# A change to a kernel

A Trainium2 kernel in raw Bass. Each change is traced through the code before it is run; then its result is given, and at the end why.

## The inputs

From the reference program:

~~~python
D_MODEL = 2048
BATCH = 1
SEQ = 1024
DEPTH = 1
DEC_BATCH = 8
DEC_SEQ = 16
PAST_LEN = 1024
CHUNK = 64
WINDOW = 128
WIN_CHUNKS = WINDOW // CHUNK
ATT_WIDTH = D_MODEL // 2
GLA_WIDTH = D_MODEL - ATT_WIDTH
HEAD_DIM = 64
N_HEADS = ATT_WIDTH // HEAD_DIM
N_KV = 4
GQA_REP = N_HEADS // N_KV
N_GLA = 4
GLA_DV = GLA_WIDTH // N_GLA
GLA_DK = GLA_DV // 2
GLA_KW = N_GLA * GLA_DK
GATE_RANK = 16
GATE_TAU = 16.0
EPS = 1e-6
ATT_SCALE = HEAD_DIM ** -0.5
ATT_CACHE = min(WINDOW, PAST_LEN)
IN_SIZES = (ATT_WIDTH, N_KV * HEAD_DIM, N_KV * HEAD_DIM, ATT_WIDTH,
            GLA_KW, GLA_KW, GLA_WIDTH, GLA_WIDTH, GATE_RANK)
IN_TOTAL = sum(IN_SIZES)
SPLITS = tuple(int(s) for s in np.cumsum(IN_SIZES)[:-1])
kernel_name = "hymba_swa_sink_gla_streaming_step"
_drawn_inputs = setup_inputs
def setup_inputs(seed: int = 0) -> dict:
    key = jax.random.key(seed)
    ks = jax.random.split(key, 16)
    f32 = jnp.float32
    nrm = jax.random.normal
    return {
        "x_prompt": nrm(ks[0], (BATCH, SEQ, D_MODEL), f32),
        "x_sample": nrm(ks[1], (DEC_BATCH, DEC_SEQ, D_MODEL), f32),
        "cache_k": nrm(ks[2], (DEPTH, DEC_BATCH, ATT_CACHE, N_KV, HEAD_DIM), f32),
        "cache_v": nrm(ks[3], (DEPTH, DEC_BATCH, ATT_CACHE, N_KV, HEAD_DIM), f32),
        "state_gla": nrm(ks[4], (DEPTH, DEC_BATCH, N_GLA, GLA_DK, GLA_DV), f32) * 0.5,
        "norm_g": 1.0 + 0.02 * nrm(ks[5], (DEPTH, D_MODEL), f32),
        "w_in": nrm(ks[6], (DEPTH, D_MODEL, IN_TOTAL), f32) * D_MODEL ** -0.5,
        "w_gate_up": nrm(ks[7], (DEPTH, GATE_RANK, GLA_KW), f32) * GATE_RANK ** -0.5,
        "b_gate": 0.1 * nrm(ks[8], (DEPTH, GLA_KW), f32),
        "q_norm_g": 1.0 + 0.02 * nrm(ks[9], (DEPTH, HEAD_DIM), f32),
        "k_norm_g": 1.0 + 0.02 * nrm(ks[10], (DEPTH, HEAD_DIM), f32),
        "sinks": 0.5 * nrm(ks[11], (DEPTH, N_HEADS), f32),
        "gla_norm_g": 1.0 + 0.02 * nrm(ks[12], (DEPTH, GLA_DV), f32),
        "w_out": nrm(ks[13], (DEPTH, ATT_WIDTH + GLA_WIDTH, D_MODEL), f32) * (ATT_WIDTH + GLA_WIDTH) ** -0.5,
    }
def setup_inputs(seed=0):
    import zlib
    import numpy as np
    out = dict(_drawn_inputs(seed))
    spreads = {}
    factors = {'q_norm_g': 64.0, 'sinks': 64.0, 'gla_norm_g': 23.926}
    for name, (base, spread) in spreads.items():
        noise = np.random.default_rng([zlib.crc32(name.encode()), seed]).standard_normal(out[name].shape)
        drawn = base * np.exp(spread * noise) if base else spread * noise
        out[name] = __import__('jax').numpy.asarray(drawn.astype(out[name].dtype))
    for name, factor in factors.items():
        out[name] = (out[name] * factor).astype(out[name].dtype)
    return out
~~~

## The kernel

This version passes the check below. Parts that the changes do not touch are left out, as marked.

~~~python
from contextlib import ExitStack
import concourse.bass as bass
from concourse import mybir
P = 128
D_MODEL = 2048
SEQ = 1024
DEC_BATCH = 8
DEC_SEQ = 16
CACHE = 128
HEAD_DIM = 64
N_HEADS = 16
N_KV = 4
GQA = N_HEADS // N_KV
N_GLA = 4
DK = 128
# ... lines 16 to 20 left out
TOK = SEQ + DEC_BATCH * DEC_SEQ
NT = TOK // P
NTP = SEQ // P
KT = D_MODEL // P
TN = 384
NG = TOK // TN
PAD = P
Q0, K0, V0, GA0, GQ0, GK0, GV0, GG0, LR0 = 0, 1024, 1280, 1536, 2560, 3072, 3584, 4608, 5632
IN_TOTAL = LR0 + RANK
# ... lines 30 to 36 stand in the diff
DEC_LEVELS = (8, 4, 2, 1)
F32 = mybir.dt.float32
F32R = mybir.dt.float32r
# ... lines 40 to 42 left out
AX = mybir.AxisListType
ds = bass.ds
# ... lines 45 to 52 left out
def project_in(nc, sem, dram):
    (x_p, x_s, cache_k, cache_v, state, norm_g, w_in, w_up, b_gate, qg, kg, sinks, gla_g, consts, tables,
     win_kp, win_vp, gla_p, win_ks, win_vs, gla_s, h_t, o_t) = dram
    with ExitStack() as ctx:
        def sb(name, shape, dt=F32):
            return ctx.enter_context(nc.sbuf_tensor(name, shape, dt))
# ... lines 59 to 61 left out
        w_hi = sb("w_hi", [P, KT, P], F32R)
        w_lo = sb("w_lo", [P, KT, P], F32R)
        xn = sb("xn", [P, D_MODEL])
        work = sb("work", [P, 9216])
        consts_sb = sb("consts_sb", [P, C_MASK0])
        tables_sb = sb("tables_sb", [P, M_ALL], U8)
        w_up_sb = sb("w_up_sb", [RANK + 1, N_GLA * DK])
        lr = sb("lr", [RANK + 1, P])
        sink_row = sb("sink_row", [P, N_HEADS])
        sink_dec = sb("sink_dec", [P, 2])
# ... lines 72 to 78 stand in the diff
        x_buf = [work[:, 0:D_MODEL], raw[:, :]]
        g_row = work[:, D_MODEL:2 * D_MODEL]
        ss, var, rstd = small[:, 0:2], small[:, 2:3], small[:, 3:4]
        stage = [xn[:, TN * n:TN * n + TN] for n in range(3)]
        tmp_a = xn[:, 3 * TN:4 * TN]
        tmp_b = xn[:, 4 * TN:5 * TN]
        banks = [ctx.enter_context(nc.psum_tensor(f"p1_{i}", [P, 512], F32)) for i in range(8)]
        acc = banks[0:3]
        xt_bank = banks[3:7]
        ss_bank = banks[7]
        ub = banks[3:8]
# ... lines 90 to 99 left out
        s_mh = sem("s_mh")
        s_whi = sem("s_whi")
# ... lines 102 to 105 left out
        s_store = [sem(f"s_store{i}") for i in range(3)]
# ... lines 107 to 111 left out
        s_sig = sem("s_sig")
        s_schain = sem("s_schain")
        s_zero = sem("s_zero")
        s_zst = sem("s_zst")
        s_tab = sem("s_tab")
# ... lines 117 to 124 left out
        sa_mk = sem("sa_mk")
        sa_neg = sem("sa_neg")
        sa_o = sem("sa_o")
        sa_out = sem("sa_out")
# ... lines 129 to 132 left out
        sa_st = sem("sa_st")
        sa_t = sem("sa_t")
        sa_v = sem("sa_v")
# ... lines 136 to 143 stand in the diff
        sb_ks = sem("sb_ks")
        sb_kt = sem("sb_kt")
        sb_neg = sem("sb_neg")
        sb_new = sem("sb_new")
        sb_oc = sem("sb_oc")
        sb_pc = sem("sb_pc")
        sb_pr = sem("sb_pr")
        sb_pt = sem("sb_pt")
        sb_s = sem("sb_s")
        sb_w = sem("sb_w")
        sb_xc = sem("sb_xc")
        sb_xt = sem("sb_xt")
# ... lines 156 to 181 left out
        sl_o = sem("sl_o")
        sl_og = sem("sl_og")
# ... lines 184 to 190 stand in the diff
        sl_up = sem("sl_up")
        sl_v = sem("sl_v")
# ... lines 193 to 195 left out
        sl_zz = sem("sl_zz")
        block = ctx.enter_context(nc.Block())
# ... lines 198 to 204 stand in the diff
            sp.dma_start(consts_sb[:, :], consts[:, 0:C_MASK0]).then_inc(s_const, 16)
            sp.dma_start(g_row, norm_g[0:1, :].to_broadcast([P, D_MODEL])).then_inc(s_const, 16)
            for half in range(2):
                rows = slice(half * HEAD_DIM, half * HEAD_DIM + HEAD_DIM)
                sp.dma_start(gq_col[rows, 0:1], qg.rearrange("a d -> d a")).then_inc(s_const, 16)
                sp.dma_start(gq_col[rows, 1:2], kg.rearrange("a d -> d a")).then_inc(s_const, 16)
            def load_x(t, slot, src):
                sp.wait_ge(s_xn, t + 1)
                sp.dma_start(x_buf[slot], src).then_inc(s_x[slot], 16)
# ... lines 214 to 254 left out
            sp.wait_ge(s_zst, 16 * (GA0 - K0) // P)
            old = CACHE - DEC_SEQ
            sp.dma_start(win_ks[:, 0:old, :], cache_k[:, DEC_SEQ:CACHE, :]).then_inc(s_win, 16)
            sp.dma_start(win_vs[:, 0:old, :], cache_v[:, DEC_SEQ:CACHE, :]).then_inc(s_win, 16)
            sp.wait_ge(s_win, 32)
            for n in range(NG):
                sp.wait_ge(s_store[n], 16 * (N_ITEMS + 1))
        def wait_acc(eng, j, n):
            if n == NG - 1:
                eng.wait_ge(s_wfree, 4 * j + 8)
            else:
                eng.wait_ge(s_acc, 2 * j + (n + 1))
        def split(pool, j, n=P):
# ... lines 268 to 275 stand in the diff
        a_q = work[:, 0:1024].rearrange("p (c n) -> p c n", c=8)
        a_k = work[:, 1024:2048].rearrange("p (g n) -> p g n", g=N_KV)
# ... lines 278 to 285 left out
        def attend_pe(pe, t):
# ... lines 287 to 293 left out
            def scores(g):
                pe.wait_ge(sa_q, 16 * t + 16)
                pe.wait_ge(sa_k, 32 * t + 32)
                pe.wait_ge(sa_max, 16 * t + (4 * g + 1))
                for half in range(2):
                    rows = slice(half * HEAD_DIM, half * HEAD_DIM + HEAD_DIM)
                    for i in range(2):
                        mm = pe.matmul(bank_s[half][:, i * 256:i * 256 + 256],
                                       a_q[rows, 2 * g + i, :], a_k[rows, g, :], start=True, stop=True)
                    mm.then_inc(sa_s, 1)
            def turn(g):
                pe.wait_ge(sa_p, 16 * t + (4 * g + 4))
                pe.wait_ge(sa_pt, 8 * t + (2 * g + 1))
                pe.wait_ge(sa_vtok, t + 1)
                for kt in range(2):
                    for r in range(GQA):
                        mm = pe.transpose(bank_t[kt][:, r * P:r * P + P], a_p[:, r, kt * P:kt * P + P], ident)
                    mm.then_inc(sa_t, 1)
            def outputs(g):
                pe.wait_ge(sa_pt, 8 * t + (2 * g + 3))
                pe.wait_ge(sa_out, 4 * t + (g + 1))
                for kt in range(2):
                    mm = pe.matmul(bank_o[0:HEAD_DIM, :], a_vtok[:, kt, g * HEAD_DIM:g * HEAD_DIM + HEAD_DIM],
                                   a_pt[:, kt, :], start=(kt == 0), stop=(kt == 1))
                mm.then_inc(sa_o, 1)
# ... lines 319 to 324 left out
        class attend_act:
            def __init__(self, act):
                self.act = act
            def load(self, t):
# ... lines 329 to 331 left out
                for half in range(2):
                    act.dma_start(a_k[half * HEAD_DIM:half * HEAD_DIM + HEAD_DIM, :, :],
                                  h_t[K0:V0, ds(t * P, 2 * P)].rearrange("(g p) n -> p g n", p=HEAD_DIM))\
                       .then_inc(sa_k, 16)
                act.dma_start(a_v, h_t[V0:GA0, ds(t * P, 2 * P)].rearrange("(c p) n -> p c n", p=P))\
                   .then_inc(sa_v, 16)
# ... lines 338 to 349 stand in the diff
                act.wait_ge(sa_neg, 4 * t + (g + 1))
                act.activation(a_es, a_sk, ACT.Exp).then_inc(sa_e, 1)
                for r in range(GQA):
                    act.activation(a_p[:, r, :], a_p[:, r, :], ACT.Exp, bias=a_neg[:, r:r + 1],
                                   accum_out=a_sum[:, r:r + 1]).then_inc(sa_e, 1)
            def copy_probs(self, t, g):
                for kt in range(2):
                    self.act.wait_ge(sa_t, 8 * t + (2 * g + kt + 1))
                    self.act.activation(a_pt[:, kt, :], bank_t[kt][:, :], ACT.Copy).then_inc(sa_pt, 1)
# ... lines 359 to 366 left out
            def tile(self, t):
                def part_0():
                    self.act.wait_ge(sa_vtr, t + 1)
                    self.act.activation(a_vtok, bank_t[0][:, :].rearrange("p (k n) -> p k n", k=2), ACT.Copy)\
                        .then_inc(sa_vtok, 1)
                    self.exps(t, 0)
                    self.copy_probs(t, 0)
                    self.exps(t, 1)
                def part_1():
                    self.copy_out(t, 0)
                    self.copy_probs(t, 1)
                    self.exps(t, 2)
                    self.copy_out(t, 1)
                    self.copy_probs(t, 2)
                    self.exps(t, 3)
# ... lines 382 to 389 left out
            def __init__(self, dve):
                self.dve = dve
            def first(self):
                self.dve.sem_inc(sa_max, 1)
                self.dve.sem_inc(sa_mk, 1)
                self.dve.wait_ge(sa_mask, 16)
# ... lines 396 to 421 left out
                def part_0():
                    self.softmax(t, 0)
                    self.softmax(t, 1)
                def part_1():
                    self.softmax(t, 2)
                    self.softmax(t, 3)
# ... lines 428 to 432 left out
        l_q, l_k = work[:, 0:512], work[:, 512:1024]
# ... lines 434 to 449 left out
        def linear_stages(pe, t, dec=False):
# ... lines 451 to 458 left out
            def values():
                pe.wait_ge(sl_v, 16 * t + 16)
                pe.wait_ge(sl_on, 4 * t + 1)
                for c in range(8):
                    mm = pe.transpose(ub[1 + c // 4][:, (c % 4) * P:(c % 4) * P + P], l_v[:, c * P:c * P + P], ident)
# ... lines 464 to 470 stand in the diff
                    hs = slice(h * P, h * P + P)
                    mm = pe.matmul(ub[0][:, hs], l_k[:, hs], l_q[:, hs], start=True, stop=True)
                mm.then_inc(sl_dg, 1)
            def keys():
                pe.wait_ge(sl_zz, NZ * t + 2)
                pe.wait_ge(sl_og, 4 * t + 1)
                for h in range(N_GLA):
                    mm = pe.transpose(ub[3][:, h * P:h * P + P], l_z[0][:, h * P:h * P + P], ident)
                mm.then_inc(sl_kt, 1)
# ... lines 480 to 491 left out
            def outputs():
# ... lines 493 to 509 left out
            def turn():
                pe.wait_ge(sl_up, 4 * t + 5)
                for c in range(8):
                    if c % 2 == 0:
                        pe.wait_ge(sl_on, 4 * t + (c // 2 + 2))
                    mm = pe.transpose(ub[3 + c // 4][:, (c % 4) * P:(c % 4) * P + P], l_o[:, c * P:c * P + P], ident)
                    if c % 4 == 3:
                        mm.then_inc(sl_gt, 1)
            return logits, values, diagonal, keys, level, outputs, turn
        def linear_pe(pe, t):
            logits, values, diagonal, keys, level, outputs, turn = linear_stages(pe, t)
            stages = {2: lambda: (logits(), values()), 5: diagonal, 12: keys,
                      34: lambda: level(len(LEVELS) - 1), 38: outputs, 46: turn}
            for i in range(len(LEVELS) - 1):
                stages[13 + 3 * i] = lambda i=i: level(i)
            return stages
        class linear_act:
            def __init__(self, act):
                self.act = act
            def load(self, t):
                act = self.act
                cols = ds(t * P + PAD, P)
                act.dma_start(lr[0:RANK, :], h_t[LR0:IN_TOTAL, cols]).then_inc(sl_lr, 16)
                act.dma_start(four(l_q), h_t[GQ0:GK0, cols].rearrange("(c p) n -> p c n", p=P)).then_inc(sl_q, 16)
                act.dma_start(four(l_k), h_t[GK0:GV0, cols].rearrange("(c p) n -> p c n", p=P)).then_inc(sl_k, 16)
                act.dma_start(l_v.rearrange("p (c n) -> p c n", c=8),
# ... lines 536 to 542 stand in the diff
                act.dma_start(l_og[:, 0:2], consts[:, 0:2]).then_inc(sl_st, 16)
                self.load(0)
                act.sem_inc(sl_og, 1)
            def exp(self, t, i, out, in_, scale):
                self.act.activation(out, in_, ACT.Exp, scale=scale / TAU).then_inc(sl_ex, 1)
            def gates(self, t, dec=False):
                act = self.act
                act.wait_ge(sl_log, t + 1)
                act.activation(l_e[0], ub[0][:, :], ACT.Abs).then_inc(sl_a, 1)
                act.wait_ge(sl_a, 3 * t + 1)
                act.activation(l_e[0], l_e[0], ACT.Exp, scale=-1.0).then_inc(sl_a, 1)
# ... lines 554 to 565 left out
            def keys(self, t):
                self.act.wait_ge(sl_kt, t + 1)
                self.act.activation(l_ktok, ub[3][:, :], ACT.Copy).then_inc(sl_ktok, 1)
# ... lines 569 to 599 left out
            def tile(self, t):
                def part_0():
                    self.gates(t)
                    self.level(t, 0, LEVELS[0])
                    self.keys(t)
                    self.level(t, 1, LEVELS[1])
                def part_1():
                    for i in range(2, 6):
                        self.level(t, i, LEVELS[i])
# ... lines 609 to 614 left out
                return part_0, part_1, part_2
        class linear_dve:
            def __init__(self, dve):
# ... lines 618 to 625 stand in the diff
                dve.wait_ge(sl_ini, 3)
                dve.sem_inc(sl_up, 1)
                dve.sem_inc(sl_on, 1)
            def distance(self, t, i, n, at):
# ... lines 630 to 633 left out
                dve.tensor_tensor(l_e[i % 2].rearrange("p (m n) -> p m n", n=n), b,
                                  b[:, :, at:at + 1].to_broadcast([P, 4 * P // n, n]), ALU.subtract).then_inc(sl_d, 1)
            def copy_diagonal(self, t):
                dve = self.dve
                dve.wait_ge(sl_dg, t + 1)
                dve.nop(nofuse=True)
# ... lines 640 to 647 stand in the diff
                dve.wait_ge(sl_la, t + 1)
                m = M_SCAN_DEC if dec else M_SCAN
                dve.tensor_tensor_scan(l_b, tables_sb[:, m:m + 512], l_e[1], 0.0, ALU.mult, ALU.add)\
                   .then_inc(sl_b, 1)
                dve.wait_ge(sl_b, t + 1)
                n = DEC_SEQ if dec else P
# ... lines 654 to 660 stand in the diff
                dve.wait_ge(sl_ex, NZ * t + 2)
                dve.wait_ge(sl_k, 16 * t + 16)
                dve.tensor_tensor(l_z[0], l_k, l_e[1], ALU.mult).then_inc(sl_zz, 1)
# ... lines 664 to 709 left out
                def part_0():
                    self.gates(t)
                    self.level(t, 0, LEVELS[0])
                    self.level(t, 1, LEVELS[1])
                    self.take(t, 0, LEVELS[0])
                def part_1():
                    for i in range(2, 6):
                        self.level(t, i, LEVELS[i])
                        self.take(t, i - 1, LEVELS[i - 1])
# ... lines 719 to 726 left out
        T = NTP
# ... lines 728 to 777 left out
            def load(h):
                act.dma_start(d_s[h % 2].rearrange("p (s e) -> p s e", s=DEC_BATCH),
                              state[:, h].rearrange("s d e -> d s e")).then_inc(sd_in[h % 2], 16)
# ... lines 781 to 834 left out
        def update(dve, h):
            for s in range(DEC_BATCH):
# ... lines 837 to 839 left out
                dve.scalar_tensor_tensor(out=sh, in0=sh, scalar=l_eb[:, m:m + 1],
                                         in1=d_bank[s // 2][:, (s % 2) * DV:(s % 2) * DV + DV],
                                         op0=ALU.mult, op1=ALU.add).then_inc(sd_up, 1)
        KEYS = CACHE + DEC_SEQ
# ... lines 844 to 851 stand in the diff
        b_ptn = work[0:DEC_SEQ, 3392:3648]
        b_vnew = work[0:DEC_SEQ, 3648:3904]
        b_qb = work[:, 3904:4032].rearrange("p (g n) -> p g n", g=2)
        b_vb = work[:, 4032:4064].rearrange("p (c n) -> p c n", c=2)
        b_o = work[0:HEAD_DIM, 4064:6112].rearrange("p (h n) -> p h n", h=N_HEADS)
        b_ex = [work[:, 6112 + 256 * i:6368 + 256 * i] for i in range(4)]
# ... lines 858 to 886 stand in the diff
                    for half in range(2):
                        rows = slice(half * HEAD_DIM, half * HEAD_DIM + HEAD_DIM)
# ... lines 889 to 990 stand in the diff
            split(pool, 0, RANK)
            with pool.Fori(1, 1 + N_ITEMS) as j:
                split(pool, j)
        @block.scalar
        def _(act):
            act.sem_inc(s_wfree, 4)
            act.sem_inc(s_staged, 3)
            act.wait_ge(s_const, 16 * 6)
            def x_tile(t, slot, m):
                act.wait_ge(s_x[slot], m)
# ... lines 1001 to 1019 left out
            def item_silu(j, n):
                wait_acc(act, j, n)
                act.wait_ge(s_staged, j * NG + (n + 3))
                act.activation(tmp_a, acc[n][:, 0:TN], ACT.Exp, scale=-1.0).then_inc(s_sig, 1)
            def nothing(j, n):
                pass
            def item(j, before, now, unit=(lambda: None, lambda: None, lambda: None)):
                before(j - 1, 2)
                unit[0]()
                now(j, 0)
                unit[1]()
                now(j, 1)
                unit[2]()
            act.sem_inc(s_ssq, 1)
            item(1, nothing, item_norm_b)
# ... lines 1035 to 1057 stand in the diff
            with pe.Fori(0, NT) as t:
                pe.wait_ge(s_xn, t + 3)
                for b in range(4):
# ... lines 1061 to 1065 left out
            def item(j, cols, norm=False, norm_before=False, stages={}):
                for n in range(NG):
                    pe.wait_ge(s_staged, NG * j + (n + 1))
                    for k in range(KT):
# ... lines 1070 to 1077 left out
                        tok = slice(n * TN, n * TN + TN)
# ... lines 1079 to 1087 left out
            def sum_squares(j, n):
                pe.wait_ge(s_sq, (j - 1) * NG + (n + 1))
                pe.wait_ge(s_v, (j - 1) * NG + (n + 1))
                pe.matmul(ss_bank[:, 0:TN], ones_pair, tmp_a, start=True, stop=True).then_inc(s_ssq, 1)
            pe.wait_ge(s_xlo, 4 * NT + 4)
            item(0, RANK)
            item(1, P, norm=True)
# ... lines 1095 to 1109 stand in the diff
            dve.sem_inc(s_v, 1)
            dve.sem_inc(s_xlo, 4)
            dve.wait_ge(s_const, 16 * 6)
            dve.tensor_scalar(gq_col[:, 0:1], gq_col[:, 0:1], HEAD_DIM ** -0.5, None, ALU.mult)\
               .then_inc(s_nchain, 1)
            def x_tile(t, slot):
# ... lines 1116 to 1119 left out
                dve.scalar_tensor_tensor(out=xn[:, :], in0=x_buf[slot], scalar=rstd[:, 0:1],
                                         in1=g_row, op0=ALU.mult, op1=ALU.mult).then_inc(s_xn, 1)
                for b in range(4):
                    dve.wait_ge(s_xhi, 4 * t + (b + 1))
                    dst = x_lo[:, 4 * b:4 * b + 4, ds(t * P, P)]
# ... lines 1125 to 1131 left out
            dve.wait_ge(s_xt, 4 * NT + 4)
            dve.memset(xn[:, 5 * TN:5 * TN + PAD], 0.0).then_inc(s_zero, 1)
            def staging_free(j, n):
                dve.wait_ge(s_store[n], 16 * j)
            def done(ins):
                ins.then_inc(s_staged, 1)
            def plain(j, n, rows=P, first=False):
                wait_acc(dve, j, n)
# ... lines 1140 to 1145 stand in the diff
                    dve.tensor_scalar(tmp_b, ss_bank[:, 0:TN], 1.0 / HEAD_DIM, EPS, ALU.mult, ALU.add)\
                       .then_inc(s_v, 1)
                    dve.wait_ge(s_sd, (j - 1) * NG + (n + 1))
                    staging_free(j, n)
                    dve.reciprocal(stage[n], tmp_b).then_inc(s_nchain, 1)
                    dve.wait_ge(s_nchain, (j - 1) * NG + (n + 2))
                    done(dve.scalar_tensor_tensor(out=stage[n], in0=acc[n][:, 0:TN],
                                                  scalar=gq_col[:, which:which + 1], in1=stage[n],
# ... lines 1154 to 1161 stand in the diff
                dve.wait_ge(s_schain, base + 2)
                staging_free(j, n)
                done(dve.tensor_tensor(stage[n], acc[n][:, 0:TN], tmp_a, ALU.mult))
            def item(j, before, now, unit=(lambda: None, lambda: None, lambda: None)):
                before(j - 1, 2)
                unit[0]()
                now(j, 0)
                unit[1]()
                now(j, 1)
                unit[2]()
# ... lines 1172 to 1177 left out
            n_q = (K0 - Q0) // P
            with dve.Fori(2, 1 + n_q) as j:
                item(j, q, q)
# ... lines 1181 to 1202 stand in the diff
        def sb(name, shape, dt=F32):
            return ctx.enter_context(nc.sbuf_tensor(name, shape, dt))
        m_hi = sb("m_hi", [P, KT, TOK], F32R)
        m_lo = sb("m_lo", [P, KT, TOK], F32R)
        w_raw = sb("wo_raw", [P, KT, WCH])
        w_hi = sb("wo_hi", [P, KT, WCH], F32R)
# ... lines 1209 to 1212 left out
        acc = [ctx.enter_context(nc.psum_tensor(f"p2_{i}", [P, 512], F32)) for i in range(3)]
# ... lines 1214 to 1350 left out
def hybrid_step(nc, x_p, x_s, cache_k, cache_v, state, norm_g, w_in, w_up, b_gate, qg, kg, sinks, gla_g, w_out,
                consts, tables, y_p, y_s, win_kp, win_vp, gla_p, win_ks, win_vs, gla_s):
    flat = "a b t g d -> (a b) t (g d)"
    h_t = nc.dram_tensor("h_t", [IN_TOTAL, PAD + TOK], F32, kind="Internal").ap()
    o_t = nc.dram_tensor("o_t", [D_MODEL, TOK], F32, kind="Internal").ap()
    x_p = x_p.rearrange("a t d -> (a t) d")
    x_s = x_s.rearrange("b t d -> (b t) d")
    with ExitStack() as ctx:
        def sem(name):
            return ctx.enter_context(nc.semaphore(name))
# ... lines 1361 to 1411 left out
~~~

## The check

Each version is built for the chip and then run in the instruction-level simulator with its race detector on. The run must end, and the outputs must be finite and agree with the reference within bounds. A version can fail by a data race, a semaphore race, a deadlock, NaN or inf, wrong values, a read of memory that it has not written, or a refusal by the build. The simulator fills memory that was never written with NaN and refuses most reads of bytes that still belong to an earlier tile.

## Change 1, to the kernel above

~~~diff
--- before.py
+++ after.py
@@ -30,7 +30,9 @@
 N_QK = (V0 - Q0) // P
 N_PLAIN = (GA0 - Q0 + GG0 - GQ0) // P
 N_ITEMS = (IN_TOTAL - RANK) // P
-J_GLA = 1 + N_PLAIN + NTP
+J_ATT = 1 + (GA0 - Q0) // P
+J_DEC = J_ATT + NTP
+J_GLA = 1 + N_PLAIN
 WCH = 256
 NCH = D_MODEL // WCH
 LEVELS = (64, 32, 16, 8, 4, 2, 1)
@@ -72,7 +74,8 @@
         gq_col = sb("gq_col", [P, 2])
         gn_col = sb("gn_col", [P, 2])
         small = sb("small", [P, 96])
-        mhalf = sb("mhalf", [P, 4])
+        mhalf = sb("mhalf", [P, 1])
+        zeros = sb("zeros", [P, P])
         ident = consts_sb[:, C_IDENT:C_IDENT + P]
         ones_pair = consts_sb[:, C_PAIR:C_PAIR + P]
         seq_col = consts_sb[:, C_SEQ:C_SEQ + DEC_BATCH]
@@ -136,8 +139,8 @@
         sa_vtok = sem("sa_vtok")
         sa_vtr = sem("sa_vtr")
         sb_av = sem("sb_av")
-        sb_ck = [sem(f"sb_ck{i}") for i in range(2)]
-        sb_cv = [sem(f"sb_cv{i}") for i in range(2)]
+        sb_ck = sem("sb_ck")
+        sb_cv = sem("sb_cv")
         sb_dv = sem("sb_dv")
         sb_e = sem("sb_e")
         sb_in = sem("sb_in")
@@ -184,7 +187,6 @@
         sl_on = sem("sl_on")
         sl_p = sem("sl_p")
         sl_q = sem("sl_q")
-        sl_qs = sem("sl_qs")
         sl_rs = sem("sl_rs")
         sl_sq = sem("sl_sq")
         sl_st = sem("sl_st")
@@ -198,7 +200,7 @@
         w_v = w_in.rearrange("(k p) n -> p k n", p=P)
         def w_raw(k, n):
             return raw[:, k * P:k * P + 4 * P].rearrange("p (k n) -> p k n", k=4)[:, :, 0:n]
-        RUNS = [(1, 13, Q0), (13, 1 + N_PLAIN, GQ0), (1 + N_PLAIN, J_GLA, GA0), (J_GLA, 1 + N_ITEMS, GG0)]
+        RUNS = [(1, J_ATT, Q0), (J_ATT, J_GLA, GQ0), (J_GLA, J_GLA + 8, GA0), (J_GLA + 8, 1 + N_ITEMS, GG0)]
         @block.sync
         def _(sp):
             sp.dma_start(work[:, 2 * D_MODEL:2 * D_MODEL + M_ALL], tables).then_inc(s_tload, 16)
@@ -268,8 +270,8 @@
             for k in range(0, KT, 4):
                 pool.wait_ge(s_w[k // 4], 16 * j + 16)
                 pool.wait_ge(s_wfree, 4 * j + (k // 4 + 1))
-                pool.nop(nofuse=True)
-                pool.tensor_copy(w_hi[:, k:k + 4, 0:n], w_raw(k, n)).then_inc(s_whi, 1)
+                pool.tensor_tensor(w_hi[:, k:k + 4, 0:n], w_raw(k, n), zeros[:, 0:n].unsqueeze(1)
+                                   .to_broadcast([P, 4, n]), ALU.add).then_inc(s_whi, 1)
                 pool.wait_ge(s_whi, 4 * j + (k // 4 + 1))
                 pool.tensor_tensor(w_lo[:, k:k + 4, 0:n], w_raw(k, n), w_hi[:, k:k + 4, 0:n].bitcast(F32),
                                    ALU.subtract).then_inc(s_wready, 1)
@@ -338,12 +340,12 @@
             def first(self):
                 self.act.sem_inc(sa_pt, 1)
                 self.act.sem_inc(sa_out, 1)
-                for n in range(NG):
-                    self.act.wait_ge(s_store[n], 16 * 13)
-                self.act.wait_ge(s_zst, 16 * (GA0 - K0) // P)
                 self.act.dma_start(a_mask, consts[:, C_MASK0:C_ALL].rearrange("p (m n) -> p m n", m=2))\
                     .then_inc(sa_mask, 16)
                 self.act.dma_start(a_o[:, 0:2], consts[0:HEAD_DIM, 0:2]).then_inc(sa_st, 16)
+                for n in range(NG):
+                    self.act.wait_ge(s_store[n], 16 * J_ATT)
+                self.act.wait_ge(s_zst, 16 * (GA0 - K0) // P)
                 self.load(0)
             def exps(self, t, g):
                 act = self.act
@@ -464,7 +466,7 @@
                     if c % 4 == 3:
                         mm.then_inc(sl_vtr, 1)
             def diagonal():
-                pe.wait_ge(sl_qs, t + 1)
+                pe.wait_ge(sl_q, 16 * t + 16)
                 pe.wait_ge(sl_k, 16 * t + 16)
                 pe.wait_ge(sl_la, t + 1)
                 for h in range(N_GLA):
@@ -536,7 +538,6 @@
                               h_t[GV0:GG0, cols].rearrange("(c p) n -> p c n", p=P)).then_inc(sl_v, 16)
             def first(self):
                 act = self.act
-                act.wait_ge(sa_st, 16 * (4 * NTP + 1))
                 act.wait_ge(sl_ini, 3)
                 for n in range(NG):
                     act.wait_ge(s_store[n], 16 * (1 + N_PLAIN))
@@ -618,8 +619,7 @@
                 self.dve = dve
             def first(self):
                 dve = self.dve
-                dve.wait_ge(sa_out, 4 * NTP + 1)
-                dve.wait_ge(sa_mk, NTP + 1)
+                dve.wait_ge(sb_w, 16 * 5)
                 dve.memset(l_s, 0.0).then_inc(sl_ini, 1)
                 dve.memset(l_att, 0.0).then_inc(sl_ini, 1)
                 dve.memset(lr[:, :], 1.0).then_inc(sl_ini, 1)
@@ -640,8 +640,6 @@
                 dve.copy_predicated(l_att, tables_sb[:, M_DIAG:M_DIAG + 512], ub[0][:, :]).then_inc(sl_dcp, 1)
             def gates(self, t, dec=False):
                 dve = self.dve
-                dve.wait_ge(sl_q, 16 * t + 16)
-                dve.tensor_scalar(l_q, l_q, DK ** -0.5, None, ALU.mult).then_inc(sl_qs, 1)
                 dve.wait_ge(sl_a, 3 * t + 3)
                 dve.scalar_tensor_tensor(out=l_e[1], in0=ub[0][:, :], scalar=0.0, in1=l_e[0], op0=ALU.min,
                                          op1=ALU.subtract).then_inc(sl_la, 1)
@@ -654,7 +652,7 @@
                 self.distance(t, -1, n, n - 1)
                 self.copy_diagonal(t)
                 dve.wait_ge(sl_ex, NZ * t + 1)
-                dve.wait_ge(sl_qs, t + 1)
+                dve.wait_ge(sl_q, 16 * t + 16)
                 dve.tensor_tensor(l_qe, l_q, l_e[0], ALU.mult).then_inc(sl_zz, 1)
                 s = (DEC_LEVELS if dec else LEVELS)[0]
                 self.distance(t, 0, 2 * s, s - 1)
@@ -844,8 +842,8 @@
         b_q = work[:, 0:1024].rearrange("p (g r n) -> p g r n", g=2, r=GQA)
         b_kn = work[:, 1024:1280].rearrange("p (c n) -> p c n", c=2)
         b_vn = work[:, 1280:1536].rearrange("p (c n) -> p c n", c=2)
-        b_ck = [work[:, 1536:1792], work[:, 1792:2048]]
-        b_cv = [work[:, 2048:2304], work[:, 2304:2560]]
+        b_ck = work[:, 1536:1792]
+        b_cv = work[:, 2048:2304]
         b_ks = work[:, 2560:2848].rearrange("p (g n) -> p g n", g=2)
         b_p = work[:, 2848:3136].rearrange("p (g n) -> p g n", g=2)
         b_ptc = work[:, 3136:3392]
@@ -858,29 +856,25 @@
         b_kp = work[:, 7136:7392].rearrange("p (c n) -> p c n", c=2)
         b_vp = work[:, 7392:7648].rearrange("p (c n) -> p c n", c=2)
         b_mx, b_mn, b_neg, b_sk, b_es, b_sum, b_den = (small[:, 8 + 2 * i:10 + 2 * i] for i in range(7))
-        kb, vb, sb_, pb, nb, ob = banks[0:6]
-        def sequences(eng, body, last):
-            with eng.Fori(0, DEC_BATCH // 2 - 1) as i:
-                for slot in range(2):
-                    body(2 * i + slot, slot, 16 * i + 16, False)
-            for slot in range(2):
-                body(DEC_BATCH - 2 + slot, slot, 16 * (DEC_BATCH // 2), True)
-        def cached_pe(pe):
-            pe.wait_ge(sb_in, 16 * 8)
-            pe.wait_ge(sl_og, 4 * NT + 1)
-            for i, x in enumerate((b_kp, b_vp, b_kn, b_vn)):
-                for c in range(2):
-                    mm = pe.transpose(ub[i][:, c * P:c * P + P], x[:, c, :], ident)
-                mm.then_inc(sb_xt, 1)
-            pe.wait_ge(sb_xc, 4)
-            def body(b, slot, m, last):
-                pe.wait_ge(sb_ck[slot], m)
+        kb, vb, sb_, pb, nb = ub
+        ob = kb
+        def cached_pe(pe, b, first=False):
+            def exports():
+                pe.wait_ge(sb_in, 16 * 8)
+                pe.wait_ge(sa_out, 4 * NTP + 1)
+                for i, x in enumerate((b_kp, b_vp, b_kn, b_vn)):
+                    for c in range(2):
+                        mm = pe.transpose(ub[i][:, c * P:c * P + P], x[:, c, :], ident)
+                    mm.then_inc(sb_xt, 1)
+            def keys():
+                pe.wait_ge(sb_ck, 16 * b + 16)
                 pe.wait_ge(sb_new, b + 1)
                 for gp in range(2):
-                    pe.transpose(kb[:, gp * P:gp * P + P], b_ck[slot][:, gp * P:gp * P + P], ident)
+                    pe.transpose(kb[:, gp * P:gp * P + P], b_ck[:, gp * P:gp * P + P], ident)
                 for c in range(2):
                     mm = pe.transpose(vb[0:DEC_SEQ, c * P:c * P + P], b_vb[:, c, :], ident)
                 mm.then_inc(sb_kt, 1)
+            def scores():
                 pe.wait_ge(sb_ks, b + 1)
                 pe.nop(nofuse=True)
                 for gp in range(2):
@@ -889,102 +883,127 @@
                         mm = pe.matmul(sb_[rows, gp * KEYS:gp * KEYS + KEYS], b_qb[rows, gp, :], b_ks[rows, gp, :],
                                        start=True, stop=True)
                 mm.then_inc(sb_s, 1)
+            def turn():
                 pe.wait_ge(sb_pr, 2 * b + 2)
                 for gp in range(2):
-                    pe.transpose(pb[:, gp * P:gp * P + P], b_p[:, gp, 0:CACHE], ident)
+                    mm = pe.transpose(pb[:, gp * P:gp * P + P], b_p[:, gp, 0:CACHE], ident)
+                mm.then_inc(sb_pt, 1)
                 for gp in range(2):
                     mm = pe.transpose(nb[0:DEC_SEQ, gp * P:gp * P + P], b_p[:, gp, CACHE:KEYS], ident)
                 mm.then_inc(sb_pt, 1)
-                pe.wait_ge(sb_cv[slot], m)
-                pe.wait_ge(sb_pc, b + 1)
-                pe.wait_ge(sb_oc, b + 1)
+            def outputs():
+                pe.wait_ge(sb_cv, 16 * b + 16)
+                pe.wait_ge(sb_pc, 2 * b + 2)
                 for g in range(N_KV):
                     cols = slice((g // 2) * P + (g % 2) * HEAD_DIM, (g // 2) * P + (g % 2) * HEAD_DIM + HEAD_DIM)
                     dims = slice(g * HEAD_DIM, g * HEAD_DIM + HEAD_DIM)
-                    pe.matmul(ob[0:HEAD_DIM, dims], b_cv[slot][:, dims], b_ptc[:, cols], start=True, stop=False)
+                    pe.matmul(ob[0:HEAD_DIM, dims], b_cv[:, dims], b_ptc[:, cols], start=True, stop=False)
                     mm = pe.matmul(ob[0:HEAD_DIM, dims], b_vnew[:, dims], b_ptn[:, cols], start=False, stop=True)
                 mm.then_inc(sb_av, 1)
-            sequences(pe, body, None)
-        def cached_act(act):
-            q_v = h_t[Q0:K0, PAD + SEQ:PAD + TOK].rearrange("(g f r d) n -> f d g r n", g=2, f=2, r=GQA)
-            for half in range(2):
-                for gp in range(2):
-                    act.dma_start(b_q[half * HEAD_DIM:half * HEAD_DIM + HEAD_DIM, gp], q_v[half][:, gp])\
+            def first_keys():
+                exports()
+                pe.wait_ge(sb_xc, 4)
+                keys()
+            return {12: first_keys if first else keys, 20: scores, 32: turn, 42: outputs}
+        class cached_act:
+            def __init__(self, act):
+                self.act = act
+            def load(self, b, which):
+                dst, src, s = ((b_ck, cache_k, sb_ck), (b_cv, cache_v, sb_cv))[which]
+                self.act.dma_start(dst, src[ds(b, 1)].rearrange("a t n -> (a t) n")).then_inc(s, 16)
+            def first(self):
+                act = self.act
+                act.wait_ge(sa_st, 16 * (4 * NTP + 1))
+                q_v = h_t[Q0:K0, PAD + SEQ:PAD + TOK].rearrange("(g f r d) n -> f d g r n", g=2, f=2, r=GQA)
+                for half in range(2):
+                    for gp in range(2):
+                        act.dma_start(b_q[half * HEAD_DIM:half * HEAD_DIM + HEAD_DIM, gp], q_v[half][:, gp])\
+                           .then_inc(sb_in, 16)
+                for x, row, col in ((b_kn, K0, PAD + SEQ), (b_vn, V0, PAD + SEQ),
+                                    (b_kp, K0, PAD + SEQ - P), (b_vp, V0, PAD + SEQ - P)):
+                    act.dma_start(x, h_t[row:row + 256, col:col + P].rearrange("(c p) n -> p c n", p=P))\
                        .then_inc(sb_in, 16)
-            for x, row, col in ((b_kn, K0, PAD + SEQ), (b_vn, V0, PAD + SEQ),
-                                (b_kp, K0, PAD + SEQ - P), (b_vp, V0, PAD + SEQ - P)):
-                act.dma_start(x, h_t[row:row + 256, col:col + P].rearrange("(c p) n -> p c n", p=P))\
-                   .then_inc(sb_in, 16)
-            def load(b, slot):
-                act.dma_start(b_ck[slot], cache_k[ds(b, 1)].rearrange("a t n -> (a t) n")).then_inc(sb_ck[slot], 16)
-                act.dma_start(b_cv[slot], cache_v[ds(b, 1)].rearrange("a t n -> (a t) n")).then_inc(sb_cv[slot], 16)
-            load(0, 0)
-            load(1, 1)
-            for i in range(4):
-                act.wait_ge(sb_xt, i + 1)
-                act.activation(b_ex[i], ub[i][:, 0:256], ACT.Copy).then_inc(sb_xc, 1)
-            act.wait_ge(sb_xc, 4)
-            act.dma_start(win_kp, b_ex[0]).then_inc(sb_w, 16)
-            act.dma_start(win_vp, b_ex[1]).then_inc(sb_w, 16)
-            act.dma_start(win_ks[:, CACHE - DEC_SEQ:CACHE, :], b_ex[2]).then_inc(sb_w, 16)
-            act.dma_start(win_vs[:, CACHE - DEC_SEQ:CACHE, :], b_ex[3]).then_inc(sb_w, 16)
-            act.sem_inc(sb_oc, 1)
-            def body(b, slot, m, last):
-                act.wait_ge(sb_kt, b + 1)
-                act.activation(b_ks[:, :, 0:CACHE], kb[:, 0:256].rearrange("p (g n) -> p g n", g=2), ACT.Copy)
-                act.activation(b_vnew, vb[0:DEC_SEQ, 0:256], ACT.Copy).then_inc(sb_ks, 1)
-                act.wait_ge(sb_neg, b + 1)
-                act.activation(b_es, b_sk, ACT.Exp)
-                for gp in range(2):
-                    act.activation(b_p[:, gp, :], sb_[:, gp * KEYS:gp * KEYS + KEYS], ACT.Exp,
-                                   bias=b_neg[:, gp:gp + 1], accum_out=b_sum[:, gp:gp + 1]).then_inc(sb_e, 1)
-                act.wait_ge(sb_pt, b + 1)
-                act.activation(b_ptc, pb[:, 0:256], ACT.Copy)
-                act.activation(b_ptn, nb[0:DEC_SEQ, 0:256], ACT.Copy).then_inc(sb_pc, 1)
-                act.wait_ge(sb_av, b + 2)
-                act.activation(b_o[:, :, ds(b * DEC_SEQ, DEC_SEQ)],
-                               ob[0:HEAD_DIM, 0:256].rearrange("p (h n) -> p h n", h=N_HEADS), ACT.Copy)\
-                   .then_inc(sb_oc, 1)
-                if not last:
-                    load(b + 2, slot)
-            sequences(act, body, None)
-            act.wait_ge(sb_oc, DEC_BATCH + 1)
-            act.dma_start(o_t[0:D_MODEL // 2, SEQ:TOK].rearrange("(h d) n -> d h n", d=HEAD_DIM), b_o)\
-               .then_inc(sb_w, 16)
-            act.wait_ge(sb_w, 16 * 5)
-        def cached_dve(dve):
-            dve.wait_ge(sb_in, 16 * 8)
-            dve.sem_inc(sb_av, 1)
-            def body(b, slot, m, last):
-                tok = ds(b * DEC_SEQ, DEC_SEQ)
-                dve.wait_ge(sb_av, b + 1)
-                dve.tensor_copy(b_qb.rearrange("p g (r n) -> p g r n", r=GQA), b_q[:, :, :, tok])
-                dve.tensor_copy(b_vb, b_vn[:, :, tok])
-                dve.tensor_copy(b_ks[:, :, CACHE:KEYS], b_kn[:, :, tok]).then_inc(sb_new, 1)
-                dve.wait_ge(sb_s, b + 1)
-                dve.tensor_reduce(b_mx, sb_[:, 0:2 * KEYS].rearrange("p (g n) -> p g n", g=2), AX.X, ALU.max)\
-                   .then_inc(sb_dv, 1)
-                dve.wait_ge(sb_dv, 5 * b + 1)
-                dve.tensor_tensor(b_mn, b_mx, sink_dec[:, :], ALU.max).then_inc(sb_dv, 1)
-                dve.wait_ge(sb_dv, 5 * b + 2)
-                dve.tensor_scalar(b_neg, b_mn, -1.0, None, ALU.mult).then_inc(sb_dv, 1)
-                dve.wait_ge(sb_dv, 5 * b + 3)
-                dve.tensor_tensor(b_sk, sink_dec[:, :], b_neg, ALU.add).then_inc(sb_neg, 1)
-                dve.wait_ge(sb_e, 2 * b + 2)
-                dve.tensor_tensor(b_den, b_sum, b_es, ALU.add).then_inc(sb_dv, 1)
-                dve.wait_ge(sb_dv, 5 * b + 4)
-                dve.reciprocal(b_den, b_den).then_inc(sb_dv, 1)
-                dve.wait_ge(sb_dv, 5 * b + 5)
-                for gp in range(2):
-                    dve.tensor_scalar(b_p[:, gp, :], b_p[:, gp, :], b_den[:, gp:gp + 1], None, ALU.mult)\
-                       .then_inc(sb_pr, 1)
-            sequences(dve, body, None)
+                self.load(0, 0)
+                self.load(0, 1)
+                act.wait_ge(sa_mk, NTP + 1)
+                for i in range(4):
+                    act.wait_ge(sb_xt, i + 1)
+                    act.activation(b_ex[i], ub[i][:, 0:256], ACT.Copy).then_inc(sb_xc, 1)
+                act.wait_ge(sb_xc, 4)
+                act.dma_start(win_kp, b_ex[0]).then_inc(sb_w, 16)
+                act.dma_start(win_vp, b_ex[1]).then_inc(sb_w, 16)
+                act.dma_start(win_ks[:, CACHE - DEC_SEQ:CACHE, :], b_ex[2]).then_inc(sb_w, 16)
+                act.dma_start(win_vs[:, CACHE - DEC_SEQ:CACHE, :], b_ex[3]).then_inc(sb_w, 16)
+            def sequence(self, b):
+                act = self.act
+                more = not (type(b) is int and b == DEC_BATCH - 1)
+                def part_0():
+                    act.wait_ge(sb_kt, b + 1)
+                    act.activation(b_ks[:, :, 0:CACHE], kb[:, 0:256].rearrange("p (g n) -> p g n", g=2), ACT.Copy)
+                    act.activation(b_vnew, vb[0:DEC_SEQ, 0:256], ACT.Copy).then_inc(sb_ks, 1)
+                    if more:
+                        self.load(b + 1, 0)
+                    act.wait_ge(sb_neg, b + 1)
+                    act.activation(b_es, b_sk, ACT.Exp)
+                    for gp in range(2):
+                        act.activation(b_p[:, gp, :], sb_[:, gp * KEYS:gp * KEYS + KEYS], ACT.Exp,
+                                       bias=b_neg[:, gp:gp + 1], accum_out=b_sum[:, gp:gp + 1]).then_inc(sb_e, 1)
+                    act.wait_ge(sb_pt, 2 * b + 1)
+                    act.activation(b_ptc, pb[:, 0:256], ACT.Copy).then_inc(sb_pc, 1)
+                    act.wait_ge(sb_pt, 2 * b + 2)
+                    act.activation(b_ptn, nb[0:DEC_SEQ, 0:256], ACT.Copy).then_inc(sb_pc, 1)
+                    act.wait_ge(sb_av, b + 2)
+                    act.activation(b_o[:, :, ds(b * DEC_SEQ, DEC_SEQ)],
+                                   ob[0:HEAD_DIM, 0:256].rearrange("p (h n) -> p h n", h=N_HEADS), ACT.Copy)\
+                       .then_inc(sb_oc, 1)
+                    if more:
+                        self.load(b + 1, 1)
+                return part_0, lambda: None, lambda: None
+            def last(self):
+                self.act.wait_ge(sb_oc, DEC_BATCH)
+                self.act.dma_start(o_t[0:D_MODEL // 2, SEQ:TOK].rearrange("(h d) n -> d h n", d=HEAD_DIM), b_o)\
+                    .then_inc(sb_w, 16)
+                self.act.wait_ge(sb_w, 16 * 5)
+        class cached_dve:
+            def __init__(self, dve):
+                self.dve = dve
+            def first(self):
+                self.dve.wait_ge(sb_in, 16 * 8)
+                self.dve.sem_inc(sb_av, 1)
+            def sequence(self, b):
+                dve = self.dve
+                def part_0():
+                    tok = ds(b * DEC_SEQ, DEC_SEQ)
+                    dve.wait_ge(sb_av, b + 1)
+                    dve.tensor_copy(b_qb.rearrange("p g (r n) -> p g r n", r=GQA), b_q[:, :, :, tok])
+                    dve.tensor_copy(b_vb, b_vn[:, :, tok])
+                    dve.tensor_copy(b_ks[:, :, CACHE:KEYS], b_kn[:, :, tok]).then_inc(sb_new, 1)
+                    dve.wait_ge(sb_s, b + 1)
+                    dve.tensor_reduce(b_mx, sb_[:, 0:2 * KEYS].rearrange("p (g n) -> p g n", g=2), AX.X, ALU.max)\
+                       .then_inc(sb_dv, 1)
+                    dve.wait_ge(sb_dv, 5 * b + 1)
+                    dve.tensor_tensor(b_mn, b_mx, sink_dec[:, :], ALU.max).then_inc(sb_dv, 1)
+                    dve.wait_ge(sb_dv, 5 * b + 2)
+                    dve.tensor_scalar(b_neg, b_mn, -1.0, None, ALU.mult).then_inc(sb_dv, 1)
+                    dve.wait_ge(sb_dv, 5 * b + 3)
+                    dve.tensor_tensor(b_sk, sink_dec[:, :], b_neg, ALU.add).then_inc(sb_neg, 1)
+                def part_1():
+                    dve.wait_ge(sb_e, 2 * b + 2)
+                    dve.tensor_tensor(b_den, b_sum, b_es, ALU.add).then_inc(sb_dv, 1)
+                    dve.wait_ge(sb_dv, 5 * b + 4)
+                    dve.reciprocal(b_den, b_den).then_inc(sb_dv, 1)
+                    dve.wait_ge(sb_dv, 5 * b + 5)
+                    for gp in range(2):
+                        dve.tensor_scalar(b_p[:, gp, :], b_p[:, gp, :], b_den[:, gp:gp + 1], None, ALU.mult)\
+                           .then_inc(sb_pr, 1)
+                return part_0, part_1, lambda: None
         @block.gpsimd
         def _(pool):
             pool.memset(mhalf[:, :], -0.5).then_inc(s_mh, 1)
+            pool.memset(zeros[:, :], 0.0).then_inc(s_mh, 1)
             pool.wait_ge(s_tload, 16)
             pool.tensor_copy(tables_sb[:, :], work[:, 2 * D_MODEL:2 * D_MODEL + M_ALL]).then_inc(s_tables, 1)
-            pool.wait_ge(s_mh, 1)
+            pool.wait_ge(s_mh, 2)
             with pool.Fori(0, NT) as t:
                 pool.wait_ge(s_var, t + 1)
                 pool.tensor_tensor(rstd, var, mhalf[:, 0:1], ALU.pow).then_inc(s_rstd, 1)
@@ -1035,23 +1054,29 @@
             with act.Fori(2, 1 + N_QK) as j:
                 item(j, item_norm_b, item_norm_b)
             item(1 + N_QK, item_norm_b, nothing)
-            with act.Fori(2 + N_QK, 1 + N_PLAIN) as j:
-                item(j, nothing, nothing)
+            item(2 + N_QK, nothing, nothing)
             attend = attend_act(act)
             act.wait_ge(s_tab, 16 * 21)
             act.wait_ge(s_tables, 1)
             attend.first()
-            item(1 + N_PLAIN, nothing, item_silu, attend.tile(0))
-            with act.Fori(2 + N_PLAIN, J_GLA - 1) as j:
-                item(j, item_silu, item_silu, attend.tile(j - (1 + N_PLAIN)))
-            item(J_GLA - 1, item_silu, item_silu, attend.tile(NTP - 1))
+            with act.Fori(J_ATT, J_DEC - 1) as j:
+                item(j, nothing, nothing, attend.tile(j - J_ATT))
+            item(J_DEC - 1, nothing, nothing, attend.tile(NTP - 1))
+            cached = cached_act(act)
+            cached.first()
+            with act.Fori(J_DEC, J_GLA - 1) as j:
+                item(j, nothing, nothing, cached.sequence(j - J_DEC))
+            item(J_GLA - 1, nothing, nothing, cached.sequence(DEC_BATCH - 1))
+            cached.last()
             linear = linear_act(act)
             linear.first()
-            with act.Fori(J_GLA, 1 + N_ITEMS) as j:
+            item(J_GLA, nothing, item_silu, linear.tile(0))
+            with act.Fori(J_GLA + 1, J_GLA + NTP) as j:
                 item(j, item_silu, item_silu, linear.tile(j - J_GLA))
+            with act.Fori(J_GLA + NTP, 1 + N_ITEMS) as j:
+                item(j, item_silu, item_silu)
             item_silu(N_ITEMS, 2)
             decode_act(act, linear)
-            cached_act(act)
         @block.tensor
         def _(pe):
             pe.wait_ge(s_const, 16 * 6)
@@ -1095,15 +1120,18 @@
             with pe.Fori(2, 1 + N_QK) as j:
                 item(j, P, norm=True, norm_before=True)
             item(1 + N_QK, P, norm_before=True)
-            with pe.Fori(2 + N_QK, 1 + N_PLAIN) as j:
+            item(2 + N_QK, P)
+            pe.wait_ge(s_tab, 16 * 21)
+            with pe.Fori(J_ATT, J_DEC) as j:
+                item(j, P, stages=attend_pe(pe, j - J_ATT))
+            item(J_DEC, P, stages=cached_pe(pe, 0, True))
+            with pe.Fori(J_DEC + 1, J_GLA) as j:
+                item(j, P, stages=cached_pe(pe, j - J_DEC))
+            with pe.Fori(J_GLA, J_GLA + NTP) as j:
+                item(j, P, stages=linear_pe(pe, j - J_GLA))
+            with pe.Fori(J_GLA + NTP, 1 + N_ITEMS) as j:
                 item(j, P)
-            pe.wait_ge(s_tab, 16 * 21)
-            with pe.Fori(1 + N_PLAIN, J_GLA) as j:
-                item(j, P, stages=attend_pe(pe, j - (1 + N_PLAIN)))
-            with pe.Fori(J_GLA, 1 + N_ITEMS) as j:
-                item(j, P, stages=linear_pe(pe, j - J_GLA))
             decode_pe(pe)
-            cached_pe(pe)
         @block.vector
         def _(dve):
             dve.sem_inc(s_xn, 2)
@@ -1140,6 +1168,10 @@
                 if not first:
                     staging_free(j, n)
                 done(dve.tensor_copy(stage[n][0:rows, :], acc[n][0:rows, 0:TN]))
+            def scaled(j, n):
+                wait_acc(dve, j, n)
+                staging_free(j, n)
+                done(dve.tensor_scalar(stage[n], acc[n][:, 0:TN], DK ** -0.5, None, ALU.mult))
             def normed(which):
                 def run(j, n):
                     dve.wait_ge(s_ssq, (j - 1) * NG + (n + 2))
@@ -1154,8 +1186,8 @@
                                                   op0=ALU.mult, op1=ALU.mult))
                 return run
             def silu(j, n):
-                base = (j - (1 + N_PLAIN)) * (2 * NG) + 2 * n
-                dve.wait_ge(s_sig, (j - (1 + N_PLAIN)) * NG + (n + 1))
+                base = (j - J_GLA) * (2 * NG) + 2 * n
+                dve.wait_ge(s_sig, (j - J_GLA) * NG + (n + 1))
                 dve.tensor_scalar(tmp_a, tmp_a, 1.0, None, ALU.add).then_inc(s_schain, 1)
                 dve.wait_ge(s_schain, base + 1)
                 dve.reciprocal(tmp_a, tmp_a).then_inc(s_schain, 1)
@@ -1181,22 +1213,31 @@
             item(n_q + 1, q, k)
             item(n_q + 2, k, k)
             item(n_q + 3, k, plain)
-            with dve.Fori(n_q + 4, 1 + N_PLAIN) as j:
-                item(j, plain, plain)
+            item(n_q + 4, plain, plain)
             attend = attend_dve(dve)
             dve.wait_ge(s_tab, 16 * 21)
             dve.wait_ge(s_tables, 1)
             attend.first()
-            item(1 + N_PLAIN, plain, silu, attend.tile(0))
-            with dve.Fori(2 + N_PLAIN, J_GLA) as j:
-                item(j, silu, silu, attend.tile(j - (1 + N_PLAIN)))
+            n_gq = (GK0 - GQ0) // P
+            item(J_ATT, plain, scaled, attend.tile(0))
+            with dve.Fori(J_ATT + 1, J_ATT + n_gq) as j:
+                item(j, scaled, scaled, attend.tile(j - J_ATT))
+            item(J_ATT + n_gq, scaled, plain, attend.tile(n_gq))
+            with dve.Fori(J_ATT + n_gq + 1, J_DEC) as j:
+                item(j, plain, plain, attend.tile(j - J_ATT))
+            cached = cached_dve(dve)
+            cached.first()
+            with dve.Fori(J_DEC, J_GLA) as j:
+                item(j, plain, plain, cached.sequence(j - J_DEC))
             linear = linear_dve(dve)
             linear.first()
-            with dve.Fori(J_GLA, 1 + N_ITEMS) as j:
+            item(J_GLA, plain, silu, linear.tile(0))
+            with dve.Fori(J_GLA + 1, J_GLA + NTP) as j:
                 item(j, silu, silu, linear.tile(j - J_GLA))
+            with dve.Fori(J_GLA + NTP, 1 + N_ITEMS) as j:
+                item(j, silu, silu)
             silu(N_ITEMS, 2)
             decode_dve(dve, linear)
-            cached_dve(dve)
 def project_out(nc, sem, dram):
     x_p, x_s, w_out, h_t, o_t, y_p, y_s = dram
     with ExitStack() as ctx:
~~~

### Trace

1. Hunks in order.
- Constants: `J_ATT`, `J_DEC` are new and `J_GLA` moves.
- `mhalf` shrinks to one column; `zeros` [P,P] is new.
- `sb_ck`, `sb_cv` become single semaphores; `sl_qs` goes.
- `RUNS` is rewritten.
- Pool `split`: the copy into `w_hi` becomes an add of `zeros`.
- Attention `first`: the mask and `a_o` DMAs move before the store waits.
- GLA: `diagonal`, `first` and `gates` change waits; the scaling of `l_q` goes.
- Cached decode: single `b_ck`/`b_cv`, banks `kb, vb, sb_, pb, nb = ub`, `ob = kb`, work split into stages inside projection items 21 to 28.
- Pool, ACT, PE and DVE drivers: attention at `J_ATT`, decode at `J_DEC`, GLA at `J_GLA`. DVE gains `scaled`, and `silu` is rebased.

2. Indices. `N_PLAIN` = (1536+2048)/128 = 28 and `N_ITEMS` = 44. `J_ATT` = 13, `J_DEC` = 21, `J_GLA` = 29. The runs are (1,13), (13,29), (29,37), (37,45), with 12, 16, 8 and 8 items, so columns Q..V, GQ..GV, GA and GG are each covered once. `silu` subtracts 29, as `1 + N_PLAIN` did. Closed.

3. Pool. Are `zeros` written before being read? Both memsets increment `s_mh`, and `pool.wait_ge(s_mh, 2)` precedes the loops. `zeros[:, 0:n].unsqueeze(1)` broadcasts to [P,4,n], for n = 16 and 128. All operands are SBUF, which GpSimd may access. `w_lo` still waits on `s_whi`. `mhalf[:, 0:1]` fits one column. Closed.

4. Scaling. q occupies GQ0..GK0, 4 items, 13 to 16. DVE runs `item(13, plain, scaled)`, a loop over 14..16 with `scaled, scaled`, then `item(17, scaled, plain)`, whose "before" handles (16,2). So (12,2) is plain and (13..16, 0..2) are scaled. The removed multiply in `gates` served both the prompt and `dec=True`, so both get the factor once. `diagonal` and the `l_qe` product now wait on `sl_q`, the load itself. Closed.

5. Attention start: could it deadlock? DVE `attend.first()` waits `sa_mask` 16 before it reaches `plain(12, 2)`. ACT `first` waits `s_store[2]` ≥ 16·13, which needs that `plain(12, 2)`. The mask DMA now comes ahead of the store wait, so DVE proceeds. Closed for the printed lines. The issue point of the DMAs behind `s_tab` is left out.

6. Decode start. ACT finishes tile 7 in item 20 and waits `sa_st`, then issues eight `sb_in` loads. DVE waits `sb_in` 128 before `plain(20, 2)`. PE item 21 at n=0 needs `s_staged` 64. Three of those are initial, so 61 real ones suffice: items 0..19 and (20,0). PE therefore reaches stage 12 without (20,2). `exports` waits `sb_in` and `sa_out` 33; ACT copies and raises `sb_xc` to 4; `keys()` follows. No cycle.

7. Decode middle trip, b=3 (item 24). DVE part_0 waits `sb_av` ≥ 4 (one initial plus three), then gives `sb_new` 4. PE `keys` waits `sb_ck` 64 and `sb_new` 4, then raises `sb_kt` 4. ACT fills `b_ks`, raises `sb_ks` 4 and loads `b_ck` for b=4. `scores` at stage 20 raises `sb_s` 4; DVE sends `sb_neg` 4; ACT raises `sb_e` to 8; DVE part_1 sets `sb_pr` 8; `turn` at 32 sets `sb_pt` 7 and 8; ACT sets `sb_pc` 8; `outputs` at 42 sets `sb_av` 5. ACT then copies `ob` and raises `sb_oc` 4. The counts agree and no cycle appears.

8. Buffers across sequences. `b_ck` is reloaded after `sb_kt`, hence after its transposes. `b_cv` is reloaded after `sb_av`. `sb_` is rewritten by `scores(b+1)` after `sb_ks` b+2, which ACT raises after its exps of b; DVE's maximum of b also precedes its `sb_new` b+2. `pb` and `nb` are rewritten after `sb_pr` of b+1, which follows `sb_e` from ACT after its `sb_pc` copies. `vb` is rewritten in `keys(b+1)` after `outputs(b)`, which waited `sb_pc`, later on ACT than the `b_vnew` copy. Closed.

9. Bank `kb`, now also `ob`: does anything hold `keys(b+1)` until ACT has read `ob` for b? The reader is `act.wait_ge(sb_av, b + 2)` followed by the copy of `ob[0:HEAD_DIM, 0:256]`, whose only increment is `sb_oc`. The next writer is `pe.transpose(kb[:, gp * P:gp * P + P], b_ck...)` at stage 12 of the next item: same bank 3, same columns 0:256, overlapping partitions 0 to 63.

10. Waits before that writer, with b=0 read and b=1 write. `sb_ck` ≥ 32 comes from `self.load(1, 0)`, which ACT issues right after `sb_ks` 1, well before its `ob` copy, so it proves nothing. `sb_new` ≥ 2 comes from DVE after `sb_av` ≥ 2, the very event ACT waits for. DVE and ACT are released together, and DVE does not wait for ACT's copy. DVE's earlier `sb_e` wait also precedes the copy.

11. Can the projection waits of item 22 supply the order? `s_staged` comes from DVE `plain`, which waits `s_acc` or `s_wfree`; the weights come from pool; the stores wait in `s_store`. In these items ACT runs `nothing, nothing`, so its `ob` copy signals none of them. `sb_oc` is now waited only in `last`, by ACT, at `DEC_BATCH`. The removed `pe.wait_ge(sb_oc, b + 1)` was the PE's wait on that copy, and when it stood `ob` was also a bank of its own. Parts of PE `item` are left out, but they are unchanged and would have to wait on `sb_oc` to help.

12. Does `sb_cv` help? `load(b + 1, 1)` is issued after the copy, but PE waits for it only in `outputs(b+1)` at stage 42, after `keys(b+1)`. So it does not. In time, about 18 stages of projection matmuls lie between `outputs(b)` and `keys(b+1)`, so real overlap is unlikely, yet nothing orders the two. The Trainium skill's PSUM page says a TensorE write and a ScalarE read of one bank and quadrant must be guarded by a semaphore, as the hardware neither arbitrates nor stalls.

13. Remaining places. At the switch to GLA, ACT `last` waits `sb_oc` 8 and stores; DVE `linear.first` waits `sb_w` 80, all five DMAs, before its memsets; ACT waits `sl_ini` 3. DVE then does `plain(28, 2)`, which lets `s_store[2]` reach 464. PE item 29 at n=0 needs only (28,0). No cycle. ACT `item(J_GLA, nothing, item_silu, ...)` pairs with DVE `item(J_GLA, plain, silu, ...)`; `s_sig` starts at (29,0). Closed.

14. Weighing. Legality, counts and progress hold on the printed lines. One fault stands: the ScalarE read of `ob` for sequence b against the TensorE transposes into `kb` for b+1, first at b=0 and b=1. It is unordered on every schedule, though far apart in time, so a detector that follows semaphores should report it while the values would probably be right. The forecast is a data race on PSUM bank 3.

Verdict before the run: it fails with a data race (chance of passing: 27 in 100).

### Result

The version failed with a data race.

~~~text
PsumBankConflict: PSUM bank conflict (core 0): PE WRITE(p1_3) and the earlier Activation READ(p1_3) both use PSUM bank 3, partitions 0-31, and nothing orders them: the earlier instruction is Activation instruction #462 and engine PE is only synchronized with Activation instructions through #461.
Prior Instruction I-1052 : ACT Activation out=[dt.float32@work_set:R[Activation_tmp_1050][[9216, 64], [128, 16], [1, 16]]] in=[dt.float32@p1_3_set:[[512, 64], [1, 256]], 0, 1, 0] func=ActivationFunctionType.Copy  update:S[sb_oc]++1
Current Instruction I-2865 :  PE Matmult wait:S[sb_new]>=R[PE_tmp_2862] out=[dt.float32@p1_3_set:[[512, 128], [1, 128]]] in=[dt.float32@consts_sb_set:[[264, 128], [1, 128]], dt.float32@work_set+1536:[[9216, 128], [1, 128]]] start_tensor_calc=True stop_tensor_calc=True is_transpose=True tile_size=(128, 128) tile_position=(0, 0) 
~~~

## Trying a fix

Steps 9 to 11 found this: Activation #462, I-1052, is the `ob` copy that raises `sb_oc`; I-2865 is the `keys` transpose into p1_3 from `b_ck`, waiting only `sb_new`. PE is ordered through #461. `keys(b)` must wait for b `sb_oc` counts.

~~~diff
--- before.py
+++ after.py
@@ -869,4 +869,6 @@
             def keys():
                 pe.wait_ge(sb_ck, 16 * b + 16)
+                if not first:
+                    pe.wait_ge(sb_oc, b)
                 pe.wait_ge(sb_new, b + 1)
                 for gp in range(2):
~~~

For sequence b, count b of `sb_oc` is ACT's copy of b-1, so the transposes follow that read. No initial increment is needed, since b=0 skips the wait. The copy needs only `outputs(b - 1)`, one item earlier on PE, so no cycle arises. The next increment needs `outputs(b)`, which follows the wait. The main risk is a second fault in left-out lines, such as the GLA switch or the final decode, that the first one hid. Chance of passing: 72 in 100.

The patched version passed the check.

The run confirms that `pe.wait_ge(sb_oc, b)` supplies the missing order and that the second fault feared in left-out lines does not show in the simulator; the patched version was not run on a chip. It cures the fault and keeps the shared bank. It gives up the freedom of `keys(b)`, including its transposes into `vb`, which do not need this wait, to start before ACT's copy.

## Why change 1 failed

The deciding rule comes from the message and the skill's PSUM page: accesses by two engines to one bank and quadrant need a semaphore between them. Before the change `ob` had a bank of its own, and `pe.wait_ge(sb_oc, b + 1)`, with one initial increment, held PE until ACT's copy was done. On a chip nothing prevents the overlap, but about 18 matmul stages lie between `outputs(b)`, which releases the copy, and `keys(b + 1)`, so actual harm is unsettled and not run.

The trace in hindsight. Steps 9 to 11 decided it. The recount holds: `J_ATT` 13, `J_DEC` 21, `J_GLA` 29; `s_staged` 64 for item 21; `s_store` 464; 18 stages from 42 to 12 of the next 48-stage item.

Step 11 leaned on left-out parts of PE `item`; the message settles that they give no order. Step 5 left open where the `s_tab` DMAs are issued; the pass of the patched version, which adds one PE wait and removes none, shows for the simulator that no deadlock comes of it, and bears out the progress arguments of steps 6, 7 and 13.

To carry over. When a change makes two PSUM results share a bank and quadrant, take each reader of the old result on an engine other than the next writer's, and find a semaphore whose increment shows that read complete, such as one on the read's own instruction, which the next writer waits on, directly or through a chain of waits; one that only follows the event that released the reader does not count.
